# A change to a kernel

A Trainium2 kernel in raw Bass. Each change is traced through the code before it is run; then its result is given, and at the end why.

## The inputs

From the reference program:

~~~python
D_MODEL = 1024
BATCH = 1
SEQ = 256
DEPTH = 1
MIX_WIDTH = D_MODEL
MLSTM_WIDTH = MIX_WIDTH // 2
MLSTM_HEADS = 4
MLSTM_HEAD_DIM = MLSTM_WIDTH // MLSTM_HEADS
MLSTM_CHUNK = 128
MLSTM_M_INIT = -1e30
HYENA_WIDTH = MIX_WIDTH - MLSTM_WIDTH
HYENA_GROUPS = 4
HYENA_GROUP_DIM = HYENA_WIDTH // HYENA_GROUPS
HYENA_ORDER = 2
HYENA_DIRS = 2
HYENA_BANDS = 16
HYENA_EMB_DIM = 1 + 2 * HYENA_BANDS
HYENA_FILTER_HIDDEN = 64
HYENA_WINDOW_SHIFT = 0.05
HYENA_SLOW_DECAY = -math.log(1e-2) / 1.5
HYENA_FAST_DECAY = -math.log(1e-2) / 0.3
SHORT_CONV = 3
N_GATE_COLS = 4 * MLSTM_HEADS
PROJ_COLS = 4 * MLSTM_WIDTH + N_GATE_COLS + (HYENA_ORDER + 1) * HYENA_WIDTH
N_EXPERTS = 16
EC_CAPACITY_FACTOR = 2
EXPERT_FF = 2 * D_MODEL
RMS_EPS = 1e-6
DEPTH_2 = 2
CTX_LEN = 256
GRID_W = 64
HEAD_DIM = 64
NA_HEADS = 6
NA_WIN_ROWS = 8
NA_WIN_COLS = 16
GLA_HEADS = 4
GLA_DK = 32
GLA_DV = 64
GLA_RANK = 16
GLA_GATE_NORM = 16.0
GLA_CHUNK = 64
GQA_Q_HEADS = 6
GQA_KV_HEADS = 2
Q_BLOCK = 128
def setup_inputs(seed=0):
    out = dict(first_inputs(seed))
    for name, value in second_inputs(seed + 1).items():
        if name != "x":
            out[name + "_2"] = value
    return out
def setup_inputs(seed=0):
    import zlib
    import numpy as np
    out = dict(_drawn_inputs(seed))
    spreads = {}
    factors = {'g_mix': 4.938,
     'conv_qk_b': 23.071,
     'mlstm_norm_g': 8.0,
     'hy_freq': 3.54,
     'hyena_norm_g': 5.263,
     'g_ffn': 3.836,
     'g_final': 3.102,
     'ctx_2': 4.089,
     'b_ada_2': 5.517,
     'na_rpb_2': 64.0,
     'gla_wa2_2': 6.03,
     'gla_ba_2': 57.158,
     'gla_norm_w_2': 8.0,
     'gqa_qnorm_w_2': 8.0,
     'gqa_knorm_w_2': 8.0}
    for name, (base, spread) in spreads.items():
        noise = np.random.default_rng([zlib.crc32(name.encode()), seed]).standard_normal(out[name].shape)
        drawn = base * np.exp(spread * noise) if base else spread * noise
        out[name] = jnp.asarray(drawn.astype(out[name].dtype))
    for name, factor in factors.items():
        out[name] = (out[name] * factor).astype(out[name].dtype)
    return out
~~~

## The kernel

This version passes the check below. Parts that the changes do not touch are left out, as marked.

~~~python
from contextlib import ExitStack
import concourse.bass as bass
from concourse import mybir
import numpy as np
ALU = mybir.AluOpType
ACT = mybir.ActivationFunctionType
AX = mybir.AxisListType
F32 = mybir.dt.float32
P = 128
D = 1024
KD = D // P
T = 256
TT = T // P
W = 512
# ... lines 15 to 23 left out
LANES = 8
# ... lines 25 to 123 left out
def build(nc, I, out):
    ctx = ExitStack()
    with ctx:
# ... lines 127 to 134 left out
        ring = sb("ring", [P, RING])
# ... lines 136 to 161 left out
        def KS(o, which, n, k=1):
# ... lines 163 to 203 left out
        cpad = at(28324, KD, 32)
# ... lines 205 to 221 left out
        T2 = at(23600, 8 * T)
# ... lines 223 to 285 left out
        def open_bank(pe, name, banks=ALL_BANKS):
            assert name not in place, name
            n = turn_of[banks] = turn_of.get(banks, -1) + 1
            b = banks[n % len(banks)]
            use = uses[b]
            uses[b] += 1
            place[name] = (b, use)
            if use:
                pe.wait_ge(free[b], use)
            return ps[b]
        def close_bank(ins, name):
            ins.then_inc(full[place[name][0]], 1)
        def read_bank(eng, name):
            b, use = place[name]
            eng.wait_ge(full[b], use + 1)
            return ps[b]
# ... lines 302 to 306 left out
            def step(ins, sem=None, frees=None):
                if frees is not None:
                    b, use = place[frees]
                    sem, value = free[b], use + 1
                else:
                    sem = sem or own
                    value = count(sem)
                ins.then_inc(sem, 1)
                eng.wait_ge(sem, value)
            def tell(sem):
                count(sem)
                eng.sem_inc(sem, 1)
# ... lines 319 to 326 left out
        landed = [sem(f"landed{i}") for i in range(LANES)]
# ... lines 328 to 370 left out
        late_used = sem("modulation_rows_added")
# ... lines 372 to 377 left out
        w_ada, w_in, w_out = I["w_ada"][0], I["w_in"][0], I["w_out"][0]
        def ada_slot(w, j):
            return w.rearrange("(k p) n -> p k n", p=P)[:, 2 * (j % 4):2 * (j % 4) + 2, 2048 * (j // 4):2048 * (j // 4) + 2048]
        column = {"q": 0, "k": 512, "v": 1024, "o": 1536, "x1": 2064, "x2": 2576, "z": 3088}
        ada_tiles = [(f"ada{j}", ada_slot(w_ada, j)) for j in range(12)]
        ada_tiles += [(f"ada{l}_{j}", ada_slot(I["w_ada_2"][l], j)) for l in range(2) for j in range((12, 4)[l])]
        stream, at_tile = ada_tiles[:4], 10
        for n, count in (("z", 0), ("x1", 0), ("q", 0), ("x2", 1), ("v", 1), ("o", 3), ("k", 4)):
            stream += [(n, cols(w_in, column[n], 512))] + ada_tiles[at_tile:at_tile + count]
            at_tile += count
        stream += [(f"out{j}", cols(w_out, 512 * j, 512)) for j in range(2)] + ada_tiles[at_tile:]
# ... lines 389 to 398 left out
        def row_before(i):
            return max([j for j in range(i) if row_buffer[j] == row_buffer[i]], default=None)
        n_before = len(stream)
        GROUPS = NE // 4
# ... lines 403 to 417 stand in the diff
            if st == C:
                part = slots[l]
            return lambda *names: [(f"{n}{'xc'[st]}{l}", part[n]) for n in names]
        slots, start = [{}, {}], 0
        for l, name, _, _, w, _, kt in context_blocks():
            slots[l][name] = I["context_weights"][start:start + P * kt * w].rearrange("(p k n) -> p k n", p=P, k=kt)
            start += P * kt * w
        c0, c1 = second(0, C), second(1, C)
        def two_parts(part, stage, name):
            return [(f"{stage}_a", part(name + "a")), (stage, part(name + "b"))]
        def four_parts(part, first, second, name):
            return [(stage, part(name + h)) for stage, h in zip((f"{first}_a", first, f"{second}_a", second), "abcd")]
# ... lines 430 to 439 left out
        CTX_STAGES += [(f"fr{j}", c0(f"fr{j}")) for j in range(11)] + [("mean1", []), ("var1", []), ("gates1", c1("gl_lr"))]
# ... lines 441 to 458 left out
        for s, (kind, i) in enumerate(STEPS):
            if kind == "down":
                g = i // 8
                for a in range(2):
                    stream.append((f"down{g}_{2 * (i % 8) + a}", I["w_down_slots"][2 * g + a, i % 8]))
            else:
                e = i // 2
                w = I["w_" + kind][0, e].rearrange("(h p s) n -> p h s n", p=P, s=2)
                stream += [(f"{kind}{e}_{h}", w[:, h]) for h in (2 * (i % 2), 2 * (i % 2) + 1)]
            if s in CTX_AT:
                stream += CTX_STAGES[CTX_AT[s]][1]
        n_moe = len(stream)
        for l in range(2):
            part = second(l, X)
# ... lines 473 to 481 stand in the diff
                if s in CTX_AT:
                    done.append(next(engine))
                    assert done[-1] == CTX_STAGES[CTX_AT[s]][0], (done[-1], CTX_STAGES[CTX_AT[s]])
            return run
        LEVELS = [256, 128, 64, 32, 16, 8, 4, 2, 1]
# ... lines 487 to 489 left out
        early = {n_before: 16424, n_before + 1: 20520, n_before + 6: 12312}
        dead = {"ada0_9": 5120, "ada0_10": 0, "ada0_11": 16424}
        early |= {n: dead[name] for n, (name, _) in enumerate(stream) if name in dead}
        in_queries = [name for name, _ in stream].index("ada0_11")
        landing, count = [], [0] * LANES
        place_of, after = [], []
        top = 0
        for n, (name, src) in enumerate(stream):
            count[n % LANES] += 16
            landing.append(count[n % LANES])
            size = int(np.prod(src.shape[1:]))
            if n in early:
                place_of.append((early[n] + RING, early[n] + RING + size))
                after.append(n - LANES)
                continue
            if top + size > RING:
                top = 0
            over = [m for m in range(n) if place_of[m][0] < top + size and top < place_of[m][1]]
            place_of.append((top, top + size))
            after.append(max(over + [n - LANES]))
            top += size
        fi_slot = {(l, j): n for l in range(2) for j in range(11) for n, (name, _) in enumerate(stream) if name == f"fi{j}x{l}"}
        def order(l, j):
            return 10 * l + j - 1
        def weights_summed(l, j):
            return 24 * l + (2 if j == 1 else 2 * j + 4)
        def weight_blocks(l, j):
            w = slot(fi_slot[l, j], stream[fi_slot[l, j]][1])
            return [[w[:, 4 * k:4 * k + 4, T * f:T * f + T] for f in range(2)] for k in range(2)]
        def slot(n, src):
# ... lines 520 to 522 left out
            return ring[:, slice(*place_of[n])].rearrange("p (a b) -> p a b", b=b)
        freed = []
        ADA = [[("rows", "ada", j)] for j in range(4)] + [[("turn", "ada", 0)], [("sum", "ada", 1)], [("turn", "ada", 1)], [("sum", "ada", 2)]]
        ADA += [[("rows", "ada", 10)], [("rows", "ada", 11)]]
        ADA_GROUPS = [("ada", j) for j in range(3)] + [("ada0_", j) for j in range(3)] + [("ada1_", 0)]
        for g in range(3, 7):
            name, j = ADA_GROUPS[g]
            ADA += [[("rows", name, 4 * j), ("turn", *ADA_GROUPS[g - 1])]] + [[("rows", name, 4 * j + h)] for h in range(1, 4)]
        ADA += [[("turn", "ada1_", 0)]]
        LATE = {n: name for n, (name, _) in enumerate(stream) if name[:4] == "late"}
        late_sum, late_row = at(24064, 2048), at(26112, W)
# ... lines 534 to 536 left out
        def ada_steps(rows, turn, summed):
            at_step = [0]
            def take_steps(count=1):
                for _ in range(count):
                    for kind, name, j in ADA[at_step[0]]:
                        if kind == "rows":
                            rows(name, j)
                        elif kind == "turn":
                            turn(name, j)
# ... lines 546 to 549 left out
        def pe_second(pe, take, release, release_with, skip):
# ... lines 551 to 557 left out
            def project(item, spec, banks, parts=1, st=None, turn=None, kt=KD, between={}):
                held = {}
                for h in range(parts):
                    w = take(item if parts == 1 else item[:-2] + "abcd"[h] + item[-2:])
                    for name, regions in spec:
                        if h == 0:
                            held[name] = open_bank(pe, name, banks)
                        for r, (rows_, region) in enumerate(regions):
                            last = all(r2[1] <= rows_[0] or rows_[1] <= r2[0] for r2, _ in regions[r + 1:])
                            for kk in range(kt // parts):
                                k = h * (kt // parts) + kk
                                if turn is not None and name == spec[0][0] and r == 0:
                                    pe.wait_ge(u_ready[st], KD * turn + k + 1)
# ... lines 571 to 583 left out
            def rank_and_gate(l, N, banks, turn):
                w = take("gl_g" + N)
                b = open_bank(pe, "gl_lr" + N, banks)
                for k in range(KD):
                    pe.wait_ge(u_ready[X], KD * turn + k + 1)
# ... lines 589 to 684 left out
            def level(n, st, run, N, banks):
                m_ = LEVELS[n]
# ... lines 687 to 755 left out
            def context():
# ... lines 757 to 791 left out
                def turn(n):
# ... lines 793 to 876 left out
            def raw_tile(name, w, c, turn, ks=range(KD)):
                b = ps[place[name][0]] if ks[0] else open_bank(pe, name)
                for k in ks:
                    if turn == 0 and k < 4:
                        pe.wait_ge(y_evac, 2 * GROUPS + k + 1)
                    else:
                        pe.wait_ge(raw_ready, KD * turn + k - 3)
# ... lines 884 to 904 left out
            def late_rows(i):
                pe.wait_ge(late_used, SUMMED + 4 * i)
                b = open_bank(pe, f"late_row{i}")
                for g in range(4):
                    m = mm(b[32 * g:32 * g + 32, :], ones[:, 0:32], late_sum[:, W * g:W * g + W], start=True, stop=True)
                close_bank(m, f"late_row{i}")
            def late_turn(i):
                bank, use = place[f"late_row{i}"]
                pe.wait_ge(free[bank], use + 1)
                b = open_bank(pe, f"late_col{i}")
                for x in range(4):
                    m = mm(b[:, 4 * x:4 * x + 4], late_row[:, P * x:P * x + P], ident[:, 0:P:32], start=True, stop=True)
                close_bank(m, f"late_col{i}")
            def latent(l):
# ... lines 919 to 926 stand in the diff
                        level(n, X, 1 + l, N, GLA_BANKS)
                levels(0, 1)
# ... lines 929 to 943 left out
                def out_begun(m_):
                    if m_ == 0:
                        pe.wait_ge(o_ready, 2 * l + 2)
                        held["w"] = take("wo0" + N)
                    b = open_bank(pe, f"wo{m_}_{N}", SCORE_BANKS)
                    for k in range(5):
                        mm(b[:, 0:T], held["w"][:, k, P * m_:P * m_ + P], oT[X][:, k, :], start=(k == 0), stop=False)
                keys = slice(T * l, T * l + 2 * T)
                xo = T * (1 - l)
                def scores(j):
                    if UNITS2[4 * j][:2] == ("ga", 0):
                        pe.wait_ge(rope_ready, l + 2)
                    for qt in range(2):
                        both = []
                        for e in range(2):
# ... lines 959 to 964 left out
                            both.append((name, b, e))
# ... lines 966 to 971 left out
                def turn(n):
# ... lines 973 to 1028 left out
                for m_ in range(KD):
                    if m_ == 4:
                        held["w"] = take("wo1" + N)
                    b = open_bank(pe, f"wo{m_}_{N}") if m_ >= 4 else ps[place[f"wo{m_}_{N}"][0]]
                    for k in range(0 if m_ >= 4 else 5, KD):
                        c = P * (m_ % 4)
                        m = mm(b[:, 0:T], held["w"][:, k, c:c + P], oT[X][:, k, :], start=(k == 0), stop=(k == KD - 1))
                    close_bank(m, f"wo{m_}_{N}")
                    if m_ % 4 == 3:
                        release_with(f"wo{m_}_{N}")
                    if m_:
                        mean(0, m_ - 1)
# ... lines 1041 to 1051 left out
                def product(o, tokens_, weights, turn=None):
                    for k in range(4):
                        if turn is not None:
                            pe.wait_ge(u_ready[X], KD * (2 * l + 1) + turn + k + 1)
                        m = mm(o, tokens_[:, k, :], weights[:, k, :], start=(k == 0), stop=(k == 3))
                    return m
# ... lines 1058 to 1064 left out
                (U11, U12), (U21, U22) = [[U[:, 4 * k:4 * k + 4, P * t:P * t + P] for k in range(2)] for t in range(2)]
                S1, S2, S3, S4 = tok_sum
                for j in range(1, 11):
                    only = j == 1
                    take(f"fi{j}{N}")
                    (B11, T3), (B21, B22) = weight_blocks(l, j)
# ... lines 1071 to 1090 stand in the diff
                    pe.wait_ge(pool_sums, 2 * order(l, j) + 2)
                    close_bank(product(b[:, 0:T], U22, T4), f"f3{j}_{N}")
                    b = open_bank(pe, f"f4{j}_{N}")
                    if only:
# ... lines 1095 to 1104 stand in the diff
                    b = open_bank(pe, f"fo{m_}_{N}")
                    if m_ == 0:
                        for k in range(20):
# ... lines 1108 to 1111 left out
                        for k in range(20, 22):
                            m = mm(b[:, 0:T], w[:, k, 0:P], HID[:, k, :], start=False, stop=(k == 21))
                        close_bank(m, f"fo{m_}_{N}")
# ... lines 1115 to 1122 stand in the diff
                    raw_queries(1, mean)
                else:
                    mean(1, KD - 1)
# ... lines 1126 to 1130 left out
        def _(pe):
            mm = nc.tensor.matmul
            taken = [0]
            def take(name):
                n = taken[0]
                assert stream[n][0] == name, (stream[n][0], name)
                taken[0] += 1
                pe.wait_ge(landed[n % LANES], landing[n])
                return slot(n, stream[n][1])
            def skip(name):
                assert stream[taken[0]][0] == name
                taken[0] += 1
                freed.append((late_used, SUMMED + 1 + sum(s is late_used for s, _ in freed)))
            def release(ins):
                ins.then_inc(drained, 1)
                freed.append((drained, 1 + sum(s is drained for s, _ in freed)))
            def release_with(name):
                b, use = place[name]
                freed.append((full[b], use + 1))
# ... lines 1150 to 1158 left out
            def ada_rows(name, j):
# ... lines 1160 to 1167 left out
                for k in range(2):
                    for g in range(4):
                        m = mm(row_bank[0][32 * g:32 * g + 32, :], cpad[:, 2 * h + k, :], w[:, k, W * g:W * g + W],
# ... lines 1171 to 1185 left out
            def ada_sum(name, g):
                pe.wait_ge(late_used, (0, 8, SUMMED)[g])
# ... lines 1188 to 1721 left out
        def dve_mixers(dve, step, tell):
            v = nc.vector
            tt, ts, stt = v.tensor_tensor, v.tensor_scalar, v.scalar_tensor_tensor
# ... lines 1725 to 1743 left out
            for i in range(2):
# ... lines 1745 to 1747 left out
                bb, fr = hhp[0:64, 1 + i:2 + i], hhp[0:64, 0:1]
# ... lines 1749 to 1972 left out
        def dve_moe(dve, step, tell, ada, context):
            v = nc.vector
            tt, ts, stt = v.tensor_tensor, v.tensor_scalar, v.scalar_tensor_tensor
# ... lines 1976 to 2058 left out
        def act_second(act, step, tell):
            a = nc.scalar.activation
            def evac(name, dst, f=ACT.Copy, o=0, n=2 * T, width=P, frees=True, **kw):
                b = read_bank(act, name)
                src = b[0:width, o:o + n]
                if len(dst.shape) == 3:
                    src = src.rearrange("p (a b) -> p a b", a=dst.shape[1])
                step(a(dst, src, f, **kw), frees=name if frees else None)
# ... lines 2067 to 2165 left out
            def raw_operand(turn, m):
                act.wait_ge(res_ready[X], KD * turn + m + 1)
                if m == 0:
                    act.wait_ge(raw_cols, turn + 1)
# ... lines 2170 to 2179 left out
            def context():
# ... lines 2181 to 2238 left out
                for n in range(NP):
                    if n + 1 < NP:
                        soft(n + 1)
                    evac(f"pt{n}{N}", PTc[:, n % 2])
# ... lines 2243 to 2254 left out
                for j in range(6):
                    yield f"fa{j}_a"
                    for i in range(2 if j < 5 else 1):
# ... lines 2258 to 2260 left out
                        evac(f"fa{x}_{N}", sga[:, x % 2, :], ACT.Silu)
# ... lines 2262 to 2265 left out
                for j in range(11):
                    yield f"fr{j}"
# ... lines 2268 to 2291 left out
                keys_turned(1, N)
                yield "na_v1"
# ... lines 2294 to 2299 stand in the diff
                evac("gl_qk" + N, glqk[:, 0, :], n=T, frees=False, scale=32 ** -0.5)
                evac("gl_qk" + N, glqk[:, 1, :], o=T, n=T)
# ... lines 2302 to 2305 left out
                evac("gl_v" + N, glv)
                for n in range(2, 6):
                    level(n, X, 1 + l)
                evac("ga_q0" + N, gaq[:, 0:2, :])
                upper(X, N)
                evac("ga_q1" + N, gaq[:, 2, :], n=T)
# ... lines 2312 to 2328 left out
                def turned(n):
                    _, _, qt, e = UNITS2[n]
                    evac(f"pt{n}{N}", PT[n // 4 % 2][e][:, :, P * qt:P * qt + P])
# ... lines 2332 to 2350 left out
                def turned_hidden(j):
                    evac(f"fh{j}_{N}", HID[:, 2 * j:2 * j + 2, :])
                    tell(hj_ready[X])
                for j in range(1, 11):
                    b = read_bank(act, f"f1{j}_{N}")
                    step(a(first_copy, b[:, 0:T], ACT.Copy), p1_copied)
                    if j == 1:
                        for i in range(2):
                            act.wait_ge(raw_gate, 2 * l + i + 1)
                            step(a(rawt[:, i, :], rawt[:, i, :], ACT.Silu, bias=cc[:, i:i + 1]))
# ... lines 2361 to 2372 stand in the diff
                    remodulate(X, l, 1)
                else:
# ... lines 2375 to 2394 left out
        def dve_second(dve, step, tell):
            v = nc.vector
            tt, ts, stt = v.tensor_tensor, v.tensor_scalar, v.scalar_tensor_tensor
            def enlarge(st):
                for k in range(KD):
                    dve.wait_ge(u_ready[st], k + 1)
                    x = ctx_x[st][:, k, :]
                    step(ts(x, x, ALPHA, None, ALU.mult))
            def gate_sums(st, l):
# ... lines 2404 to 2406 left out
                step(stt(out=AB2[st], in0=la[i], scalar=-1.0, in1=la[i], op0=ALU.mult, op1=ALU.max), abs_ready[st])
                dve.wait_ge(log_ready[st], l + 1)
                step(stt(out=la[i], in0=la[i], scalar=0.0, in1=AB2[st], op0=ALU.min, op1=ALU.subtract))
                step(ts(la[i], la[i], 1 / 16, None, ALU.mult))
# ... lines 2411 to 2420 left out
            def head_normed(st, l, N, q):
                ks = kslice(st, l)
                for i, x in enumerate((gaq[:, 0:2, :], gaq[:, 2, :]) if q == 0 else (gak[:, :, ks],)):
# ... lines 2424 to 2427 left out
                    step(stt(out=x, in0=x, scalar=w, in1=src, op0=ALU.mult, op1=ALU.mult), frees=name)
# ... lines 2429 to 2491 left out
            def ahead_of(st, l, r):
# ... lines 2493 to 2497 left out
                step(ts(AB_[st], bias, ALPHA, None, ALU.mult))
            def raw_columns(l, r):
                ahead_of(X, l, r)
                step(tt(GA, A2[X], pc(f"ln{r + 1}_g_{l}", 0, 8), ALU.mult))
                step(ts(raw[:, :, T], GA, -1.0, None, ALU.mult))
                step(v.tensor_copy(raw[:, :, T + 1], B2[X]), raw_cols)
            def raw_value(name, i, scale, shift=None):
# ... lines 2505 to 2508 left out
                else:
                    step(stt(out=t, in0=shift, scalar=b[:, T:T + 1], in1=b[:, 0:T], op0=ALU.mult, op1=ALU.add))
                    step(tt(t, t, scale, ALU.mult))
                return b, t
            def raw_queries(l, scale, shift=None):
                for i in range(3):
                    b, t = raw_value(f"rq{i}x{l}", i, scale, shift)
                    step(ts(naq[:, i, :], t, b[:, T + 1:T + 2], 0.125, ALU.add, ALU.mult), frees=f"rq{i}x{l}")
# ... lines 2517 to 2521 left out
            def weight_sums(l, j):
                n = fi_slot[l, j]
                (B11, B12), (B21, B22) = weight_blocks(l, j)
                T2 = w_sum[j % 2][1]
                dve.wait_ge(landed[n % LANES], landing[n])
                step(tt(B12, B22, B12, ALU.subtract), sums_made)
                step(tt(T2, B12, B11, ALU.add), sums_made)
            def raw_hidden(l, N):
                for i in range(2):
                    b, t = raw_value(f"rb{i}{N}", 2 + i, rs2, mu)
                    if i == 0:
                        dve.wait_ge(sga_ready[X], 11 * l + 1)
                    step(stt(out=HID[:, i, :], in0=t, scalar=b[:, T + 1:T + 2], in1=rawt[:, i, :], op0=ALU.add, op1=ALU.mult),
                         frees=f"rb{i}{N}")
# ... lines 2536 to 2542 left out
            def normed(st, l, r):
# ... lines 2544 to 2546 left out
                for m in range(KD):
# ... lines 2548 to 2551 left out
                    step(stt(out=x, in0=x, scalar=pc(f"ln{r + 1}_g_{l}", m), in1=rs2, op0=ALU.mult, op1=ALU.mult), xhat_ready[st])
            def carried(st, l, r):
                n = 2 * l + r
                for m in range(KD):
# ... lines 2556 to 2575 stand in the diff
                        pc("b_ada_1", 16 * i, 16).rearrange("p (g i) -> p g i", i=4), ALU.add), frees=f"late_col{i}")
            def context():
                N = "c0"
                step(ts(A2[C], mod2[:, 0, 8:16, C], 1.0, None, ALU.add))
# ... lines 2580 to 2665 left out
                for j in range(11):
                    if j == 10:
                        for m in range(KD):
                            residual(C, 0, f"fr{m // 2}_{N}", m, T * (m % 2), 40, m % 2 == 1)
                    yield f"fr{j}"
# ... lines 2671 to 2690 left out
            def latent(l):
                N = f"x{l}"
                if l == 0:
# ... lines 2694 to 2699 stand in the diff
                step(tt(qe, qe, bc(glqk[:, 0, :], 1, 2, T), ALU.mult), qe_ready)
                for n in range(3, 8):
                    level(n, X, 1 + l)
# ... lines 2703 to 2719 left out
                for j in range(NU // 4 + 1):
# ... lines 2721 to 2744 left out
                    if j == 4:
                        step(stt(out=og[X], in0=og[X], scalar=pc(f"gla_norm_{l}"), in1=grt, op0=ALU.mult, op1=ALU.mult))
# ... lines 2747 to 2756 left out
                (U11, U12), (U21, U22) = [[U[:, 4 * k:4 * k + 4, P * t:P * t + P] for k in range(2)] for t in range(2)]
                S1, S2, S3, S4 = tok_sum
# ... lines 2759 to 2762 left out
                step(tt(S2, S1, U11, ALU.subtract), sums_made)
                step(tt(S4, U12, S2, ALU.subtract), sums_made)
                raw_gates(N)
                for j in range(1, 11):
                    n = order(l, j)
                    dve.wait_ge(p1_copied, n + 1)
                    b2, b1 = read_bank(dve, f"f2{j}_{N}"), read_bank(dve, f"f1{j}_{N}")
# ... lines 2770 to 2775 stand in the diff
                    step(tt(blocks[:, 1:4:2, :], bc(with_seventh, 1, 2, T), b3[:].rearrange("p (i t) -> p i t", i=2), ALU.add), blocks_made)
                    step(tt(with_sixth, with_sixth, b3[:, T:2 * T], ALU.add), frees=f"f3{j}_{N}")
                    b4 = read_bank(dve, f"f4{j}_{N}")
                    step(tt(blocks[:, 2, :], with_sixth, b4[:, 0:T], ALU.add), frees=f"f4{j}_{N}")
                    dve.wait_ge(sga_ready[X], 11 * l + j + 1)
                    if j > 1:
# ... lines 2782 to 2800 stand in the diff
                    raw_queries(1, rs2, mu)
                    carried(X, l, 1)
# ... lines 2803 to 2817 left out
        def pool_second(pool, step, tell):
# ... lines 2819 to 2829 left out
            def weight_sums(l):
                for j in range(1, 11):
                    _, (B21, B22) = weight_blocks(l, j)
                    T1, T2, T4 = w_sum[j % 2]
                    pool.wait_ge(sums_made, weights_summed(l, j))
                    step(nc.gpsimd.tensor_tensor(T1, B22, T2, ALU.subtract), pool_sums)
                    step(nc.gpsimd.tensor_tensor(T4, B21, T2, ALU.subtract), pool_sums)
# ... lines 2837 to 2871 left out
        def _(sp):
            for dst, src in ((hw1[0:33, :], I["hy_w1"][0]), (hfe[0:33, :], I["features"]), (hhp[0:64, 0:3], I["hy_cols"])):
                sp.dma_start(dst, src).then_inc(s_hid, 16)
            for dst, src in ((hw2[0:64, :], I["hy_w2"][0]), (w3[0:64, :], I["hy_w3"][0]), (par[:], I["params"])):
                sp.dma_start(dst, src).then_inc(s_fil, 16)
            def load(n):
                name, src = stream[n]
                if after[n] >= 0:
                    sp.wait_ge(*freed[after[n]])
                v = slot(n, src)
                sp.dma_start(v, src).then_inc(landed[n % LANES], 16)
            sp.dma_start(dlt, I["hy_deltas"].to_broadcast([P, 4 * W])).then_inc(s_dlt, 16)
            sp.dma_start(xT, I["xT"].rearrange("(k p) t -> p k t", p=P)).then_inc(s_x, 16)
            load(0)
            sp.dma_start(tab[:], I["tables1"]).then_inc(s_load, 16)
            for n in range(1, 4):
                load(n)
            sp.dma_start(bv, I["b_v"].to_broadcast([P, W])).then_inc(s_row, 16)
            sp.dma_start(bg, I["b_gates"].to_broadcast([P, NG])).then_inc(s_row, 16)
            sp.dma_start(wg, I["w_gates"].rearrange("p (k n) -> p k n", k=KD)).then_inc(s_row, 16)
            sp.dma_start(wr, I["w_router"].rearrange("p (k n) -> p k n", k=KD)).then_inc(s_row, 16)
            def load_row(i):
                if i < 2:
                    read_bank(sp, ("filt111", "kim11")[i])
                if row_before(i) is not None:
                    sp.wait_ge(late_used, row_before(i) + 1)
                sp.dma_start(row_place(i), modulation_row(i)).then_inc(row_landed(i)[0], 16)
            rows_behind = {"x1": range(6), "q": range(6, 10), "x2": range(10, 12)}
            for n in range(4, n_before):
                if stream[n][0] == "ada0_9":
                    sp.wait_ge(y_ready, 2)
                if stream[n][0] == "ada0_10":
                    read_bank(sp, "num111")
                if stream[n][0] == "ada0_11":
                    sp.wait_ge(p_ready, 1)
                load(n)
                for i in rows_behind.get(stream[n][0], ()):
                    load_row(i)
            sp.wait_ge(yh_ready, 2)
            sp.dma_start(XC[:, :, T:2 * T], I["ctxT"].rearrange("(k p) t -> p k t", p=P)).then_inc(s_x, 16)
            for n in range(n_before, len(stream)):
                if n == n_before:
                    sp.wait_ge(h_ready, 2)
                    sp.wait_ge(*freed[in_queries])
                if n == n_before + 6:
                    sp.wait_ge(ht_ready, 4)
                if n == n_before + 12:
                    sp.wait_ge(xs_ready, 8)
                    sp.wait_ge(ct_ready, 2)
# ... lines 2921 to 2927 stand in the diff
                    else:
                        sp.wait_ge(o_ready, 3)
                        bank, use = place["late_col2"]
                        sp.wait_ge(free[bank], use + 1)
                    for half in range(2):
                        src_ = bass.AP(I["rpb"].tensor, (l * 42) * P, [[1, 64], [P, 42 - half], [1, 64]])
                        sp.dma_start(WW[64 * half:64 * half + 64, half:42, :], src_).then_inc(s_ww, 16)
                load(n)
            for j in range(4):
                sp.wait_ge(out_ready, 2 * j + 2)
# ... lines 2938 to 2944 stand in the diff
        x = np.tile(np.asarray(x).reshape(-1), reps)
        return x.reshape(-1, P).T
    i = inputs
    b_in = np.asarray(i["b_in"])[0]
    by_tile = lambda w: np.ascontiguousarray(np.pad(w, ((0, 0), (0, 16))).reshape(KD, P, -1).transpose(1, 0, 2).reshape(P, -1))
    a["w_router"] = by_tile(np.asarray(i["w_router"])[0])
    a["w_gates"] = by_tile(np.asarray(i["w_in"])[0][:, 4 * W:4 * W + NG])
# ... lines 2952 to 2954 left out
    c2 = np.stack([c(i["c_2"]), c(i["c_ctx_2"])], -1).reshape(P, 16)
    parts.append(c2)
    two = {"gla_norm": ("gla_norm_w_2", 2), "qnorm": ("gqa_qnorm_w_2", 2), "knorm": ("gqa_knorm_w_2", 2), "gla_ba": ("gla_ba_2", 1)}
    for l in range(2):
        for n, _ in COLS2:
            src, reps = two.get(n, (n + "_2", 1))
            parts.append(c(np.asarray(i[src])[l], reps))
    a["params"] = np.ascontiguousarray(np.concatenate(parts, 1))
    a["tables1"], a["tables2"], a["tables3"] = tables()
    a["features"] = features()
    a["hy_cols"] = np.ascontiguousarray(np.stack([np.asarray(i[n])[0] for n in ("hy_freq", "hy_b1", "hy_b2")], 1))
    a["b_v"] = np.ascontiguousarray(b_in[None, 1024:1536])
    a["b_gates"] = np.ascontiguousarray(b_in[None, 2048:2064])
    rpb = np.asarray(i["na_rpb_2"])[:, :, 4:11, :].reshape(2, 42, 31)
    a["rpb"] = np.ascontiguousarray(np.pad(rpb, ((0, 0), (0, 0), (48, P - 79))))
    w = np.asarray(i["gla_wa2_2"])
    wa = np.stack([np.pad(w[:, d], ((0, 0), (16 * d, 16 - 16 * d), (0, 0))) for d in range(2)], 1)
    a["gla_wa2"] = np.ascontiguousarray(np.tile(wa.transpose(2, 0, 1, 3), (4, 1, 1, 1)))
    blocks = [np.asarray(i[key])[l].reshape(-1, P, np.asarray(i[key]).shape[2])[k:k + kt, :, c0:c0 + w].transpose(1, 0, 2).reshape(-1)
              for l, _, key, c0, w, k, kt in context_blocks()]
    a["context_weights"] = np.concatenate(blocks)
    w = np.asarray(i["w_down"])[0].reshape(NE // 2, 2, FF // 256, P, 2 * D)
# ... lines 2977 to 2982 stand in the diff
    a["ctxT"] = np.ascontiguousarray(np.asarray(i["ctx_2"])[0].T)
    return a
def kernel(**inputs):
# ... lines 2986 to 2994 left out
    return np.ascontiguousarray(r.results[0]["out"].T)[None]
~~~

## The check

Each version is built for the chip and then run in the instruction-level simulator with its race detector on. The run must end, and the outputs must be finite and agree with the reference within bounds. A version can fail by a data race, a semaphore race, a deadlock, NaN or inf, wrong values, a read of memory that it has not written, or a refusal by the build. The simulator fills memory that was never written with NaN and refuses most reads of bytes that still belong to an earlier tile. The race detector takes semaphore waits and drains, with what follows from them, as order. Queue order serves between TensorE's matmuls and transposes, except in the row-tile case below; on another engine it does not order a compute instruction's write after an earlier compute instruction's read, whatever the distance. It also counts as data races, when nothing orders them, two engines on one PSUM bank and 32-partition quadrant, reads included; two matmuls from different row tiles of one tiling mode into one bank and quadrant; and two Pool instructions in which different Q7 cores both read or both write the same 16 partitions, the cores being counted from each operand's start partition. A wait on an engine's compute instruction covers its earlier compute instructions. Most reads of SBUF or PSUM bytes last written under another tensor's name are refused, padding included.

## Change 1, to the kernel above

~~~diff
--- before.py
+++ after.py
@@ -403,15 +403,13 @@
         UNITS = 8
         def second(l, st):
             wi, wo = I["w_in_2"][l], I["w_out_2"][l]
-            back = I["w_ffn_out_2"][l].rearrange("(k p) n -> p k n", p=P)
             part = {n: cols(wi, a, w) for n, a, w in
                     (("gl_g", 1664, 288), ("gl_lr", 1920, 32), ("gl_qkv", 1152, 512), ("gl_kv", 1280, 384), ("ga_q", 1952, 384),
                      ("ga_kv", 2336, 256), ("na_q", 0, 384), ("na_k", 384, 384), ("na_v", 768, 384))}
             part |= {"ga_k": cols(wi, 2336, P), "nv": I["w_values_2"][l].rearrange("(k p) n -> p k n", p=P)}
             part |= {f"wo{j}": cols(wo, 512 * j, 512) for j in range(2)}
             part |= {f"fi{j}": I["w_ffn_in_slots"][l, j] for j in range(11)}
-            part |= {f"fo{m}": back[:, :, P * m:P * m + P] for m in range(KD)}
-            part |= {f"fr{j}": back[:, 2 * j:2 * j + 2, :] for j in range(11)}
+            part |= {f"fo{m}": I["w_ffn_out_slots"][l, m] for m in range(KD)}
             part |= {n + "ab"[h]: src[:, 4 * h:4 * h + 4] for n, src in list(part.items()) if n[:2] not in ("fi", "fo", "fr") for h in range(2)}
             part |= {n + "abcd"[h]: cols(wi, a, w)[:, 2 * h:2 * h + 2] for n, a, w in
                      (("gl", 1152, 800), ("ga", 1952, 640), ("na_kv", 384, 768)) for h in range(4)}
@@ -473,9 +471,10 @@
             stream += part("na_q", "gl_g", "gl_qkv", "ga_q", "ga_k", "na_k", "nv", "wo0", "wo1")
             for j in range(11):
                 stream += part(f"fi{j}")
-                if l == 0 and 0 < j < 9:
-                    stream.append((f"late{j - 1}", ada_slot(I["w_ada_2"][1], j + 3)))
-            stream += part(*[f"fo{m}" for m in range(KD)])
+            for m in range(KD):
+                stream += part(f"fo{m}")
+                if l == 0:
+                    stream.append((f"late{m}", ada_slot(I["w_ada_2"][1], m + 4)))
         def stages_of(engine):
             done = []
             def run(s):
@@ -919,8 +918,12 @@
                 N, bk = f"x{l}", MAIN_BANKS
                 if l == 0:
                     raw_queries(0)
+                if l:
+                    late_rows(2)
                 rank_and_gate(l, N, bk, 2 * l)
                 forget_gates(X, l, N, bk)
+                if l:
+                    late_turn(2)
                 whole(gla(X, l, N, bk))
                 def levels(*ns):
                     for n in ns:
@@ -1071,20 +1074,18 @@
                     T1, T2, T4 = w_sum[j % 2]
                     b = open_bank(pe, f"f1{j}_{N}")
                     product(b[:, 0:T], U11, B11, turn=0 if only else None)
+                    b2 = open_bank(pe, f"f2{j}_{N}")
+                    product(b2[:, 0:T], U12, B21, turn=4 if only else None)
                     pe.wait_ge(sums_made, weights_summed(l, j) - 1)
                     if only:
                         pe.wait_ge(sums_made, 24 * l + 3)
                     close_bank(product(b[:, T:2 * T], S3, T3), f"f1{j}_{N}")
-                    b = open_bank(pe, f"f2{j}_{N}")
-                    product(b[:, 0:T], U12, B21, turn=4 if only else None)
                     pe.wait_ge(sums_made, weights_summed(l, j))
                     if only:
                         pe.wait_ge(sums_made, 24 * l + 5)
-                    close_bank(product(b[:, T:2 * T], S2, T2), f"f2{j}_{N}")
+                    close_bank(product(b2[:, T:2 * T], S2, T2), f"f2{j}_{N}")
                     if j > 1:
                         hidden_turned(j - 1)
-                    if l == 0 and j in (6, 10):
-                        late_rows(1 + j // 10)
                     b = open_bank(pe, f"f3{j}_{N}")
                     pe.wait_ge(pool_sums, 2 * order(l, j) + 1)
                     product(b[:, T:2 * T], S1, T1)
@@ -1095,10 +1096,6 @@
                         pe.wait_ge(sums_made, 24 * l + 6)
                     close_bank(product(b[:, 0:T], S4, B22), f"f4{j}_{N}")
                     release_with(f"f4{j}_{N}")
-                    if l == 0 and j < 9:
-                        skip(f"late{j - 1}")
-                    if l == 0 and j == 7:
-                        late_turn(1)
                 pe.wait_ge(hj_ready[X], 10 * l + 9)
                 for m_ in range(KD):
                     w = take(f"fo{m_}{N}")
@@ -1115,8 +1112,12 @@
                     else:
                         close_bank(tile(b[:, 0:T], w, 0, HID, kt=22), f"fo{m_}_{N}")
                     release_with(f"fo{m_}_{N}")
-                    if l == 0 and m_ == 0:
-                        late_turn(2)
+                    if l == 0:
+                        skip(f"late{m_}")
+                    if l == 0 and m_ == 3:
+                        late_rows(1)
+                    if l == 0 and m_ == 4:
+                        late_turn(1)
                     if m_:
                         mean(1, m_ - 1)
                 if l == 0:
@@ -2294,6 +2295,8 @@
                 yield "state1"
             def latent(l):
                 N = f"x{l}"
+                if l:
+                    evac("late_row2", late_row)
                 gates(X, l, N)
                 forget_gates(X, l, N)
                 gate_logs(X, l)
@@ -2361,12 +2364,12 @@
                         tell(sga_ready[X])
                     else:
                         turned_hidden(j - 1)
-                    if l == 0 and j in (6, 10):
-                        evac(f"late_row{1 + j // 10}", late_row)
                     act.wait_ge(blocks_made, 2 * order(l, j) + 1)
                     step(a(sga[:, j % 2, :].rearrange("p (i t) -> p i t", i=2), blocks[:, 0:2, :], ACT.Silu))
                     tell(sga_ready[X])
                 turned_hidden(10)
+                if l == 0:
+                    evac("late_row1", late_row)
                 centred_squares(X, l, 1, N)
                 norm_root(X, l, 1, N)
                 if l == 0:
@@ -2556,20 +2559,19 @@
                     x = ctx_x[st][:, m, :]
                     dve.wait_ge(u_ready[st], KD * (n + 1) + m + 1)
                     step(ts(x, x, ALPHA, AB_[st][:, m:m + 1], ALU.mult, ALU.add))
-            def late_half(i, k):
+            def late_slot(i):
                 n = next(n for n, name in LATE.items() if name == f"late{i}")
                 w = slot(n, stream[n][1])
-                c = cpad[:, 2 * (i % 4) + k, 0:1]
-                if k == 0:
-                    if i == 4:
-                        read_bank(dve, "late_row1")
-                    dve.wait_ge(landed[n % LANES], landing[n])
-                if i % 4 == 0 and k == 0:
-                    step(ts(late_sum, w[:, k, :], c, None, ALU.mult))
-                else:
-                    step(stt(out=late_sum, in0=w[:, k, :], scalar=c, in1=late_sum, op0=ALU.mult, op1=ALU.add))
-                if k:
-                    tell(late_used)
+                if i == 4:
+                    read_bank(dve, "late_row1")
+                dve.wait_ge(landed[n % LANES], landing[n])
+                for k in range(2):
+                    c = cpad[:, 2 * (i % 4) + k, 0:1]
+                    if i % 4 == 0 and k == 0:
+                        step(ts(late_sum, w[:, k, :], c, None, ALU.mult))
+                    else:
+                        step(stt(out=late_sum, in0=w[:, k, :], scalar=c, in1=late_sum, op0=ALU.mult, op1=ALU.add))
+                tell(late_used)
             def late_columns(i):
                 b = read_bank(dve, f"late_col{i}")
                 step(tt(mod2[:, 1, 16 * i:16 * i + 16, X].rearrange("p (g i) -> p g i", i=4), b[:, 0:16].rearrange("p (i g) -> p g i", g=4),
@@ -2694,6 +2696,8 @@
                     raw_queries(0, rs)
                     enlarge(X)
                 gate_sums(X, l)
+                if l:
+                    late_columns(2)
                 for n in range(3):
                     level(n, X, 1 + l)
                 dve.wait_ge(qe_exp, l + 1)
@@ -2770,6 +2774,8 @@
                     step(tt(with_sixth, first_copy, b2[:, T:2 * T], ALU.add))
                     step(tt(with_seventh, with_sixth, b1[:, T:2 * T], ALU.add), frees=f"f1{j}_{N}")
                     step(tt(blocks[:, 0, :], first_copy, b2[:, 0:T], ALU.add), frees=f"f2{j}_{N}")
+                    if j == 1:
+                        raw_hidden(l, N)
                     if j < 10:
                         weight_sums(l, j + 1)
                     b3 = read_bank(dve, f"f3{j}_{N}")
@@ -2782,19 +2788,15 @@
                         read_bank(dve, f"fh{j - 1}_{N}")
                     step(tt(hid_tok, sga[:, j % 2, :].rearrange("p (i t) -> p i t", i=2), blocks[:, 2:4, :], ALU.mult), blocks_made)
                     if j == 1:
-                        raw_hidden(l, N)
                         carried(X, l, 0)
-                    if l == 0 and 2 <= j < 10:
-                        late_half(j - 2, 0)
-                        late_half(j - 2, 1)
-                    if l == 0 and j == 7:
-                        late_columns(1)
-                if l == 0:
-                    late_columns(2)
                 if l == 0:
                     raw_columns(l, 1)
                 for m in range(KD):
+                    if l == 0:
+                        late_slot(m)
                     residual(X, l, f"fo{m}_{N}", m, 0, 40, True)
+                    if l == 0 and m == 5:
+                        late_columns(1)
                 centre(X, l, 1)
                 normed(X, l, 1)
                 if l == 0:
@@ -2921,7 +2923,7 @@
                     sp.dma_start(arena[:, 0:n_tab2], I["tables2"]).then_inc(s_tab2, 16)
                     sp.dma_start(wa2, I["gla_wa2"]).then_inc(s_tab2, 16)
                     sp.dma_start(tab[:, 2 * P:2 * P + n_tab3], I["tables3"]).then_inc(s_tab2, 16)
-                if stream[n][0] in ("ga_kx0", "na_qx1"):
+                if stream[n][0] in ("ga_kx0", "nvx1"):
                     l = int(stream[n][0][-1])
                     if l == 0:
                         sp.wait_ge(x3_ready, KD)
@@ -2938,7 +2940,7 @@
                 sp.dma_start(out.rearrange("(k p) t -> p k t", p=P)[:, 2 * j:2 * j + 2], xT[:, 2 * j:2 * j + 2]).then_inc(s_out, 16)
             sp.wait_ge(s_out, 64)
 _DIRECT = ["w_ada", "w_in", "w_out", "hy_w1", "hy_w2", "hy_w3", "hy_deltas", "w_gate", "w_up",
-           "w_ada_2", "w_in_2", "w_out_2", "w_ffn_out_2"]
+           "w_ada_2", "w_in_2", "w_out_2"]
 def kernel_arrays(inputs):
     a = {n: np.ascontiguousarray(inputs[n]) for n in _DIRECT}
     def c(x, reps=1):
@@ -2977,6 +2979,8 @@
     a["w_down_slots"] = np.ascontiguousarray(w.transpose(0, 2, 3, 1, 4))
     w = np.asarray(i["w_ffn_in_2"]).reshape(2, KD, P, 2, 11, 256)
     a["w_ffn_in_slots"] = np.ascontiguousarray(w.transpose(0, 4, 2, 1, 3, 5)).reshape(2, 11, P, KD, 512)
+    w = np.asarray(i["w_ffn_out_2"]).reshape(2, 22, P, KD, P)
+    a["w_ffn_out_slots"] = np.ascontiguousarray(w.transpose(0, 3, 2, 1, 4))
     w = np.asarray(i["w_in_2"])
     a["w_values_2"] = np.ascontiguousarray(np.concatenate([w[:, :, 768:1152], w[:, :, 2464:2592]], 2))
     a["xT"] = np.ascontiguousarray(np.asarray(i["x"])[0].T)
~~~

### Trace

1. Hunks in order.
 - `second`: `fo{m}` now comes from `w_ffn_out_slots[l, m]`; the latent `fr` entries go.
 - Stream: `late{m}` moves from between the `fi` tiles to just after each `fo{m}` (l = 0).
 - PE `latent`: `late_rows(2)` and `late_turn(2)` move to layer 1.
 - PE products: the `f2` bank opens before `f1` closes; `skip`, `late_rows(1)` and `late_turn(1)` move into the `fo` loop.
 - ACT: evacuations of `late_row1` and `late_row2` move.
 - DVE: `late_half` becomes `late_slot`, called before each `residual`; `late_columns` and `raw_hidden` move.
 - SP: the window-table wait moves from `na_qx1` to `nvx1`.
 - Host: `w_ffn_out_slots` is added and `w_ffn_out_2` leaves `_DIRECT`.

2. New weights. `reshape(2, 22, P, KD, P)` then `transpose(0, 3, 2, 1, 4)` gives `[l, m, p, k, n]`, so `[l, m]` is `[P, 22, 128]`, 2816 elements per partition. That equals the old `back[:, :, P*m:P*m+P]`. For the context stream, `part = slots[l]` replaces the dict, so its `fr` names come from `context_weights`. Closed.

3. Take order. The stream is now `fo0, late0, fo1, late1, ..., fo7, late7, na_qx1`. PE does `take(fo)`, `release_with(fo)`, `skip(late)`, so `freed` gets one entry per index in the same order. `skip` gives `late_used` values SUMMED+1 to SUMMED+8, and DVE's `tell(late_used)` comes once per `late_slot`. Closed.

4. Can the late rows deadlock? At m_ = 3, PE closes `fo3`, then waits `late_used` for SUMMED+4, which follows `late_slot(3)`. DVE needs `fo0` to `fo2` for that, all closed. `late_slot(4)` waits for `late_row1` full, which PE issues before `fo4`. ACT evacuates it after `turned_hidden(10)`, already needed by `fo0`. `late_turn(1)` at m_ = 4 waits for that evacuation, and DVE reads `late_col1` after `residual(5)`. No cycle shows.

5. Second half. PE `late_rows(2)` needs SUMMED+8, and layer 0 has finished its `late_slot(7)`. ACT's first action in layer 1 evacuates it, PE turns it, and DVE adds columns after `gate_sums`. `late_col2` is now opened after the layer-1 gate weights, so leaving SP's wait at `na_qx1` would have blocked those loads; at `nvx1` six tiles precede it. No cycle in the printed lines.

6. `f1`/`f2`. The `f2` first product goes into a bank different from the open `f1` bank, so neither group's first-matmul flag clears the other's bits; the Trainium skill's PSUM page limits the clear to one bank. `raw_hidden` at j = 1 waits `sga_ready`, which ACT tells in its j = 1 branch before waiting `blocks_made`. Closed as far as printed; where the `rb` products are issued is left out.

7. Slot reuse. SP waits only `freed[after[n]]`, with `after.append(max(over + [n - LANES]))`. One wait, on the newest overlapped tile, must cover all older overlapped tiles. For `late{i}` that wait is DVE's `late_used`; for `fo{i}` it is PE's `full`. Does `late{i}` used imply that PE has finished with `fo{i}`? DVE runs
 `late_slot(m)` then `residual(X, l, f"fo{m}_{N}", ...)`.
 So the `tell(late_used)` of slot i follows `residual(i-1)`, that is `fo{i-1}` full. `late_slot(i)` itself waits only for its landing (and `late_row1` at i = 4, issued after `fo3`). It does not wait for `fo{i}`. The implication fails.

8. Did the old arrangement have this gap? There `late{j-1}` followed `fi{j}`, and DVE ran `late_half` for it in iteration j+1, after `read_bank` of `f4{j}`, which is `fi{j}`'s release. Thus `late_used` implied the older `fi{j}` was free. The change removes that property.

9. Is there a load that overlaps all of `fo{i}` and only the head of `late{i}`? If an earlier load ended inside `fo{i}`, SP would already have waited for it. The dangerous load starts at or before `fo{i}` and ends inside `late{i}`. `fo` is 2816, `late` 4096, `na_qx1` is 8·384 = 3072, so such a load needs only start where a `fo` starts.
 RING is left out, so its possible values must be tried. The arena reaches at least 28324 + 256 = 28580 columns, if `at` indexes it, and the Trainium skill's SBUF page gives about 208 KiB usable, 53248 fp32 columns. RING is thus under 24668, less the other tensors.
 The eleven `fi` tiles of 4096 bring the layout to a multiple of 4096 after a wrap.

10. RING = 16384, `fo0` at 0: `fo0` 0–2816, `late0` 2816–6912, `fo1` 6912–9728, `late1` 9728–13824. `fo2` would end at 16640, so it wraps to 0. The layout repeats, every `fo` on a `fo`, up to `late7` at 9728–13824. `na_qx1` would end at 16896, so it wraps to 0–3072. It covers all of `fo6` and 256 columns of `late6`. Its index minus 8 is `fo4`, so `after` is `late6`: SP waits SUMMED+7 only.
 Starting at 4096, `na_qx1` takes 4096–7168 over `fo6` at 4096–6912 and `late6`; starting at 8192, it takes 6912–9984 over `fo6` and `late6`. Starting at 12288, `na_qx1` lands on `fo6` only, but `ga_qx1` takes 4096–7168 over `fo7` and the head of `late7`. All four starts have the pattern.

11. RING = 20480, `fo0` at 0: `fo2` is 13824–16640, `late2` would end at 20736 and wraps to 0–4096, over all of `fo0` and part of `late0`, waiting only for `late0`. Other starts shift it: `late4` over `fo2`, `late6` over `fo4`, `late3` over `fo1`, `late5` over `fo3`. RING = 12288 from 0 puts `late1` at 0–4096 over `fo0` and `late0`. The pattern appears for each size tried.

12. Can anything else order it? Take `fo6`. PE reaches its matmuls after `mean(1, 4)`. DVE reaches `late_slot(6)` after `residual(5)` and `late_columns(1)`, whose bank PE filled at m_ = 4. Neither waits for the 22 `fo6` matmuls. SP's earlier load `late7` waits on an earlier `late` slot, `late5` in the first layout. The wait that did stand at `na_qx1` (`o_ready` 3 and `late_col2` free) is now at `nvx1`, after both `na_qx1` and `ga_qx1`. So the DMA write and PE's weight reads are unordered.

13. The opposite direction: a load waiting on `fo{i+1}` that also overlaps `late{i}`. Loads are at most 4096 long, so an adjacent earlier load ended in `late{i}` and waited for it. Closed.

14. Weighing: the host layout, counters and bank order hold. The fault is that `late_used` stands in for `fo{i}`'s release while `late_slot(i)` runs ahead of `fo{i}`. The overwritten weights could give wrong values too, but the detector would meet the unordered DMA write against a PE read first. The exact tile depends on RING, which is left out. The forecast is a data race in the ring.

Verdict before the run: it fails with a data race (chance of passing: 17 in 100).

### Result

The version failed with a data race.

~~~text
RaceCondition: Single-core race (core 0)
WRITE(ring) without proper synchronization with prior op READ(ring) which is PE instruction #5965, but this WRITE is only synchronized with PE instructions through #5962. The current op is SDMA packets on HWDGE queue of SP (qSPDynamicHW) engines 0,1,2,3,4,5,6,7,8,9,10,11,12,13,14,15 (#352 on engine 0).
Prior Instruction I-7276 :  PE Matmult out=[dt.float32@ps6_set:[[512, 128], [1, 256]]] in=[dt.float32@arena_set+18944:[[29100, 128], [1, 256]], dt.float32@ring_set+7168:[[16384, 128], [1, 128]]] start_tensor_calc=False stop_tensor_calc=False tile_size=(128, 128) tile_position=(0, 0) 
Current Instruction I-16151 :  SP DMACopy wait:S[modulation_rows_added]>=19 out=[dt.float32@ring_set+6912:[[16384, 128], [384, 8], [1, 384]]] in=[dt.float32@in_w_in_2_set+2654208:[[2592, 128], [331776, 8], [1, 384]]] queue=qSPDynamicHW mode=Copy oob_is_err=True cce_op=AluOpType.bypass single_packet=False ant_dge_precooked=True  update:S[landed1]+=16
~~~

## Trying a fix

Steps 7 and 10 found this: SP's `na_qx1` write at ring 6912 waits `modulation_rows_added` 19 (`late6`), while PE #5965 reads `fo6` at 7168, ordered only through #5962. Each `late_used` tell must also follow its `fo` tile's last matmul; a wait in `late_slot` covers every load.

~~~diff
--- before.py
+++ after.py
@@ -2572,4 +2572,5 @@
                     else:
                         step(stt(out=late_sum, in0=w[:, k, :], scalar=c, in1=late_sum, op0=ALU.mult, op1=ALU.add))
+                read_bank(dve, f"fo{i}_x0")
                 tell(late_used)
             def late_columns(i):
~~~

`full` of the `fo{i}` bank now precedes count SUMMED + i + 1, so a load that waits for `late{i}` also follows PE's reads of `fo{i}`. PE closes `fo3` before `late_rows(1)` waits, and `residual` waits for the same bank next, so no cycle appears. Counts and space stay unchanged. The remaining risk is a second fault in layer 1, where `late_sum` and `late_row` now live longer in the arena. Chance of passing: 80 in 100.

The patched version passed the check.

The run confirms that the reported race is gone and that no second fault stops the patched version in the simulator; it was not run on a chip. The patch cures the fault: the sums still run beside the `fo{i}` matmuls, and only the `late_used` tell waits for them, just before `residual` waits for the same bank. That bit of early release is given up. The other place to mend is `load`: a second wait there, for the newest overlapped tile that the other engine frees, would order the same loads.

## Why change 1 failed

The rule sits in `after.append(max(over + [n - LANES]))`: one wait stands for all the older tiles under a load, so the newest tile's release must imply theirs, except where an earlier wait of SP already covers them. Before the change, `late_half` ran after DVE had read the `f4` bank of the preceding `fi` tile, and that gave the implication.

A chip is exposed too: the Trainium skill's overview says engines synchronize only through semaphores and calls unsynced access a real hazard.

The trace in hindsight. The forecast was right. Steps 7 and 10 decided it: `late_used` does not imply that `fo{i}` is free, and one of the four starts, 8192, gave "it takes 6912–9984 over `fo6` and `late6`", the columns that the message bears out.

Step 10 has one slip. For the start 12288 it says "`na_qx1` lands on `fo6` only", but 11008–14080 also overlaps the older `fo0` (12288–15104) and `fo2` and `fo4` at 11008. The conclusion stands.

Steps 9 to 11 tried sizes because RING was left out; the message gives 16384, so the 20480 and 12288 layouts of step 11 fall away. Step 6 left the `rb` products to lines not printed, and the patched version passes with that order unchanged.

To carry over. When a change moves which engine frees a buffer slot, the order of frees, or the order or size of the tiles, check every load that overlaps several older tiles: a single wait on the newest one is enough only if its release, or a wait already made by the loading engine, implies the release of all the others, whichever engine reads them.
